# A change to a kernel

A Trainium2 kernel in Tile. Each change is traced through the code before it is run; then its result is given, and at the end why.

## The inputs

From the reference program:

~~~python
D_MODEL = 1024
BATCH = 1
SEQ = 512
DEPTH = 1
CHUNK = 64
D_MIX = D_MODEL
D_MLSTM = D_MIX // 2
N_MLSTM_HEADS = 4
DH_MLSTM = D_MLSTM // N_MLSTM_HEADS
CONV_W = 4
D_GMLP = D_MIX - D_MLSTM
N_GMLP_GROUPS = 8
DG_GMLP = D_GMLP // N_GMLP_GROUPS
GMLP_BLOCK = 128
D_IN = 4 * D_MLSTM + 2 * N_MLSTM_HEADS + 2 * D_GMLP
N_EXPERT_GROUPS = 4
EXPERTS_PER_GROUP = 8
N_EXPERTS = N_EXPERT_GROUPS * EXPERTS_PER_GROUP
TOP_K = 2
D_FF_EXPERT = 512
MOE_BLOCK = 128
EPS = 1e-6
DEPTH_2 = 2
N_MIXERS = 2
N_HGRN_LAYERS = (DEPTH_2 + 1) // 2
N_ATTN_LAYERS = DEPTH_2 // 2
HGRN_EXPAND = 128
HGRN_HEADS = D_MODEL // HGRN_EXPAND
HGRN_KEY_DIM = HGRN_EXPAND
HGRN_VAL_DIM = D_MODEL // HGRN_HEADS
HGRN_QK_WIDTH = HGRN_HEADS * HGRN_KEY_DIM
HGRN_V_WIDTH = HGRN_HEADS * HGRN_VAL_DIM
HGRN_IN_WIDTH = 2 * HGRN_QK_WIDTH + 2 * HGRN_V_WIDTH
HGRN_CHUNK = 64
ATTN_HEAD_DIM = 128
DILATED_GROUPS = ((128, 1), (512, 4), (2048, 16))
HEADS_PER_GROUP = 4
N_GROUPS = len(DILATED_GROUPS)
def setup_inputs(seed=0):
    out = dict(first_inputs(seed))
    for name, value in second_inputs(seed + 1).items():
        if name != "x":
            out[name + "_2"] = value
    return out
def setup_inputs(seed=0):
    import zlib
    import numpy as np
    out = dict(_drawn_inputs(seed))
    spreads = {}
    factors = {'b_igate': 64.0,
     'g_gmlp_v': 128.384,
     'b_spatial': 200.0,
     'b_router_group': 3.001,
     'b_router_expert': 3.042,
     'norm_mix_2': 3.174,
     'norm_ffn_2': 3.084,
     'hgrn_lb_logits_2': 2.816,
     'hgrn_out_norm_2': 4.092,
     'final_norm_2': 7.119}
    for name, (base, spread) in spreads.items():
        noise = np.random.default_rng([zlib.crc32(name.encode()), seed]).standard_normal(out[name].shape)
        drawn = base * np.exp(spread * noise) if base else spread * noise
        out[name] = __import__('jax').numpy.asarray(drawn.astype(out[name].dtype))
    for name, factor in factors.items():
        out[name] = (out[name] * factor).astype(out[name].dtype)
    return out
~~~

## The kernel

This version passes the check below. Parts that the changes do not touch are left out, as marked.

~~~python
from contextlib import ExitStack
import math
import numpy as np
import concourse.bass as bass
import concourse.tile as tile
from concourse import mybir
import concourse._compat as _compat
def _warn_once_fixed(msg, *args, **kwargs):
    pass
_compat.warn_once_per_call_stack = _warn_once_fixed
_compat.log.warn_once_per_call_stack = _warn_once_fixed
FT = mybir.dt.float32
FR = mybir.dt.float32r
BF = mybir.dt.bfloat16
I32 = mybir.dt.int32
AF = mybir.ActivationFunctionType
OP = mybir.AluOpType
AX = mybir.AxisListType
ET = mybir.EngineType
PSUM = bass.MemoryType.PSUM
EPS = 1e-6
MAGIC = float(0x5F3759DF)
def unit_list(ws):
    return [(w, u) for w in ws for u in range(2)]
class Kern:
    def __init__(s, tc, a):
        s.tc, s.nc, s.a = tc, tc.nc, a
        s.slot = 0
    def rsqrt(s, ss, scale, n, out=None):
        v, sm = s.nc.vector, s.small
        m = sm.tile([128, n], FT, name=f"rs_m{n}")
        v.tensor_scalar(m, ss, scale, EPS, op0=OP.mult, op1=OP.add)
        if out is None:
            y = sm.tile([128, n], FT, name=f"rs_y{n}")
# ... lines 35 to 38 left out
        t = sm.tile([128, n], FT, name=f"rs_t{n}")
        for _ in range(3):
# ... lines 41 to 47 left out
    def evac_split(s, H, L, src, g=None):
        if g is None:
            s.nc.scalar.copy(H, src)
            s.nc.vector.tensor_sub(L, src, H.bitcast(FT))
        else:
            s.nc.scalar.activation(H, src, AF.Copy, scale=g)
            s.nc.vector.scalar_tensor_tensor(L, src, g, H.bitcast(FT), op0=OP.mult, op1=OP.subtract)
    def wload(s, src):
        tag = s.slots[s.slot % len(s.slots)]
        s.slot += 1
        if tag is None:
            w = []
            for i, nm in enumerate(("wH", "wL")):
                t = s.whl.tile([128, 1024], FR, name=nm)
# ... lines 62 to 66 left out
        w = pool.tile([128, 2048], FT, name="raw", tag=tag, bufs=1)
        s.nc.sync.dma_start(w, src)
        return w
    def wgain(s, src):
        pool, tag = s.slots[s.slot % len(s.slots)]
        s.slot += 1
        w = pool.tile([128, 2048], FT, name="raw", tag=tag, bufs=1)
        return s.row_bcast(w[:, 0:1024], src, 1024)
    def part(s, w, k):
        if isinstance(w, list):
            w, k = w[k // 2], k % 2
        return w[:, k * 512:(k + 1) * 512]
    def wsplit(s, w, u, g=None):
        with s.tc.high_priority(offset=s.ahead):
            H = s.whl.tile([128, 1024], FR, name="wH")
            L = s.whl.tile([128, 1024], FR, name="wL")
            if g is None:
                s.evac_split(H, L, w[:, u * 1024:(u + 1) * 1024])
            else:
                for k in range(2):
                    s.evac_split(H[:, k * 512:(k + 1) * 512], L[:, k * 512:(k + 1) * 512],
                                 w[:, u * 1024 + k * 512:u * 1024 + (k + 1) * 512], g[:, k:k + 1])
        return H, L
    def split_x(s):
        H = s.xp.tile([128, 8, 512], FR, name="xH")
        L = s.xp.tile([128, 8, 512], FR, name="xL")
        return H, L
    def transpose_rows(s, h, i, x, halves=(0, 4)):
        nc = s.nc
        for k in halves:
            ps = s.ps.tile([128, 4, 128], FT, name="aux")
            for kk in range(4):
                nc.tensor.transpose(ps[:, kk, :], h[:, i, (k + kk) * 128:(k + kk + 1) * 128], s.ident)
            sl = (slice(None), slice(k, k + 4), slice(i * 128, (i + 1) * 128))
            s.evac_split(x[0][sl], x[1][sl], ps)
    def row_scales(s, h, rc, i, c=None):
        nc = s.nc
        c = i if c is None else c
        sq = s.junk.tile([128, 1024], BF, name="junk")
        ss = s.small.tile([128, 1], FT, name="ss")
        nc.scalar.activation(sq, h[:, i], AF.Square, accum_out=ss)
        s.rsqrt(ss, 1.0 / 1024, 1, out=rc[:, c:c + 1])
    def spread(s, rc, pool):
        ps = s.ps.tile([128, 4, 128], FT, name="aux")
        for i in range(4):
            s.nc.tensor.transpose(ps[:, i], rc[:, i:i + 1].to_broadcast([128, 128]), s.ident)
        rb = pool.tile([128, 512], FT, name="rb")
        s.nc.scalar.copy(rb, ps.rearrange("p a b -> p (a b)"))
        return rb
    def norm_x(s, h):
        x = s.split_x()
        rc = s.small.tile([128, 4], FT, name="rc", bufs=2)
        with s.tc.high_priority(offset=400):
            for i in range(4):
                s.transpose_rows(h, i, x)
        for i in range(4):
            s.row_scales(h, rc, i)
        return x, rc
    def col(s, pool, src, n, name):
        t = pool.tile([128, n], FT, name=name)
        s.nc.scalar.dma_start(t, src)
        return t
    def dense(s, units, act, token_major, ks=None, blocks=False, g=None, order=None, pre=None):
        nc = s.nc
        out = []
        for _ in range(4):
            o = s.pm.tile([128, 512], FT, name="mm")
# ... lines 134 to 136 left out
        W = dict(pre or {})
        def split(ui):
            if ui not in W:
                w, u = units[ui]
                W[ui] = s.wsplit(w, u, None if g is None else g[:, 2 * ui:2 * ui + 2])
            return W[ui]
        seen = [0] * 4
        for k, j in order or [(k, j) for k in range(n) for j in range(4)]:
            H, L = split(k // 2)
# ... lines 146 to 159 left out
    def add_h(s, h, i, n, o, rc=None):
        hs = h[:, i, n * 512:(n + 1) * 512]
        with s.tc.high_priority(offset=s.evac):
            if rc is None:
                s.nc.vector.tensor_add(hs, o, hs)
            else:
                s.nc.vector.scalar_tensor_tensor(hs, o, rc[:, i:i + 1], hs, op0=OP.mult, op1=OP.add)
    def out_rows(s, h, w, act, k0=0, rc=None):
        nc = s.nc
        W = [s.wsplit(w, n) for n in range(2)]
        aH, aL = act
        for i in range(4):
            js = slice(i * 128, (i + 1) * 128)
            for n in range(2):
                o = s.pm.tile([128, 512], FT, name="mm")
                H, L = W[n]
# ... lines 176 to 180 left out
    def out_half(s, h, n, w, act, ks, rc=None, tiles=False):
        order = [(k, i) for i in range(4) for k in range(4)] if tiles else None
        o = s.dense(unit_list([w]), act, True, ks=ks, order=order)
        for i in range(4):
            s.add_h(h, i, n, o[i], rc)
    def row_bcast(s, t, src, n):
        s.nc.scalar.dma_start(t, bass.AP(tensor=src.tensor, offset=src.offset, ap=[[0, 128], [1, n]]))
        return t
    def bcast(s, pool, src, n, tag="big", bufs=3):
        t = pool.tile([128, n], FT, name="bc", tag=tag, bufs=bufs)
        return s.row_bcast(t, src, n)
def mixer(s, h, later):
# ... lines 193 to 202 left out
    rc = s.small.tile([128, 4], FT, name="rc", bufs=2)
# ... lines 204 to 207 left out
    cv = cst.tile([128, 8, 4], FT, name="cv")
    nc.scalar.dma_start(cv, a["conv"])
    wif = s.wk.tile([128, 8, 128], FT, name="wif", tag="big", bufs=2)
    nc.scalar.dma_start(wif, a["w_if"])
    bif = cst.tile([4, 2], FT, name="bif")
    nc.scalar.dma_start(bif, a["b_if"])
    gv = s.bcast(cst, a["g_gmlp_v"], 512, "gv", 1)
    gy = cst.tile([128, 8], FT, name="gy")
    nc.scalar.dma_start(gy, a["g_y"])
    bs = cst.tile([128, 8], FT, name="bs")
    nc.scalar.dma_start(bs, a["b_sp"])
    wsp = cst.tile([128, 8, 128], FT, name="wsp")
    nc.scalar.dma_start(wsp, a["w_sp"])
    sel = cst.tile([36, 4, 128], FR, name="sel")
# ... lines 222 to 224 left out
    va = cst.tile([128, 4, 4, 130], FT, name="va")
    v.memset(va[:, :, :, 128:130], 1.0)
    first = [(k + kk, i) for k in (0, 4) for i in range(4) for kk in range(4)]
# ... lines 228 to 231 left out
    qk = cst.tile([128, 8, 512], FT, name="qk")
    xp = s.wk.tile([128, 2, 515], FT, name="xpad", tag="big", bufs=2)
    v.memset(xp[:, :, 0:3], 0.0)
    for c in range(2):
        o = s.dense(unit_list([s.wload(a["w_in"][2 * c + 2 + i]) for i in range(2)]), x, False, g=g1)
        for j in range(4):
# ... lines 238 to 240 left out
            acc = s.wk.tile([128, 512], FT, name="t2")
# ... lines 242 to 246 left out
    wH = s.whl.tile([128, 8, 128], FR, name="wH")
    wL = s.whl.tile([128, 8, 128], FR, name="wL")
    for k in range(8):
        s.evac_split(wH[:, k], wL[:, k], wif[:, k], g1[:, k:k + 1])
    gp = s.pm.tile([128, 512], FT, name="mm")
# ... lines 252 to 254 left out
    ir = cst.tile([4, 512], FT, name="ir")
    lf = cst.tile([4, 512], FT, name="lf")
    for b, dst in ((0, ir), (1, lf)):
        v.tensor_mul(dst, gp[32 * b:32 * b + 4], rb[32 * b:32 * b + 4])
        v.tensor_scalar(dst, dst, bif[0:4, b:b + 1], None, op0=OP.add)
    ab = s.wk.tile([4, 512], FT, name="row")
    v.tensor_scalar(ab, lf, 0.0, None, op0=OP.min)
    t = s.wk.tile([4, 512], FT, name="row")
# ... lines 263 to 266 left out
    M = cst.tile([4, 512], FT, name="M")
    v.tensor_tensor_scan(M, lf, ir, 0.0, op0=OP.add, op1=OP.max)
    ones = s.wk.tile([4, 512], FT, name="row")
    v.memset(ones, 1.0)
    rowA, colB = [], cst.tile([128, 4, 4], FT, name="colB")
    pc = s.ps.tile([128, 8, 4], FT, name="aux")
    for J in range(4):
        n = 512 - 128 * J
        r = s.wk.tile([4, 512], FT, name="rowA", tag="row")[:, :n]
        v.tensor_tensor_scan(r, ones[:, :n], lf[:, 128 * J:], 0.0, op0=OP.mult, op1=OP.add)
        cb = s.wk.tile([4, 128], FT, name="cb")
        v.tensor_sub(cb, ir[:, 128 * J:128 * J + 128], r[:, 0:128])
        v.tensor_sub(r, r, M[:, 128 * J:])
        rs = cst.tile([36, n], FR, name=f"rowA{J}")
# ... lines 281 to 286 left out
    eM = cst.tile([128, 4, 4], FT, name="eM")
    nc.scalar.activation(eM, pc[:, 4:8], AF.Exp, scale=-1.0)
    so = cst.tile([128, 4, 512], FT, name="so")
# ... lines 290 to 293 left out
    nq = cst.tile([128, 4, 4], FT, name="nq")
    for hd in range(4):
        PT = []
        for J in range(4):
            n = 512 - 128 * J
            S = s.ps.tile([128, 512], FT, name="aux")
            nc.tensor.matmul(S[:, :n], qk[:, 4 + hd, 128 * J:128 * J + 128], qk[:, hd, 128 * J:], start=True, stop=True)
            R = s.ps.tile([128, 512], FT, name="aux")
            nc.tensor.matmul(R[:, :n], sel[:, hd], rowA[J], start=True, stop=True)
            E = s.wk.tile([128, 512], FT, name="t2")
# ... lines 304 to 306 left out
            pt = s.wk.tile([128, n], FT, name=f"pt{J}")
            v.scalar_tensor_tensor(pt, S[:, :n], 128.0 ** -0.5, E[:, :n], op0=OP.mult, op1=OP.mult)
            PT.append(pt)
        for I0 in (0, 2):
            N = s.ps.tile([128, 2, 130], FT, name="aux")
# ... lines 312 to 317 left out
    vg = cst.tile([128, 4, 512], FT, name="vg")
    o = s.dense(unit_list([s.wload(a["w_in"][8 + i]) for i in range(2)]), x, True, g=g1)
    vss = cst.tile([128, 4], FT, name="vss")
    for i in range(4):
        nc.scalar.activation(vg[:, i], o[i], AF.Gelu_apprx_tanh, scale=rc[:, i:i + 1])
        sq = s.wk.tile([128, 512], FT, name="t2")
# ... lines 324 to 327 left out
    u = cst.tile([128, 4, 512], FT, name="u")
# ... lines 329 to 331 left out
    aq = cst.tile([128, 4, 4], FT, name="aq")
# ... lines 333 to 336 left out
    zss = cst.tile([128, 4, 4], FT, name="zss")
    zz = so
    for i in range(4):
        sq = s.wk.tile([128, 512], FT, name="t2")
# ... lines 341 to 348 left out
    for g in range(8):
        gs = slice(g * 64, (g + 1) * 64)
        mx = s.ps.tile([128, 4, 64], FT, name="aux")
        nc.tensor.matmul(mx, wsp[:, g], vg[:, :, gs], start=True, stop=True)
        v.scalar_tensor_tensor(u[:, :, gs], mx, bs[:, g:g + 1], u[:, :, gs], op0=OP.add, op1=OP.mult)
    gss = cst.tile([128, 4, 8], FT, name="gss")
    for i in range(4):
        sq = s.wk.tile([128, 512], FT, name="t2")
# ... lines 357 to 362 left out
    def y_T(src, k0):
        for e in range(4):
            ps = s.ps.tile([128, 512], FT, name="aux")
            for i in range(4):
                nc.tensor.transpose(ps[:, i * 128:(i + 1) * 128], src[:, i, e * 128:(e + 1) * 128], s.ident)
            s.evac_split(yT[0][:, k0 + e], yT[1][:, k0 + e], ps, gy[:, k0 + e:k0 + e + 1])
    def out_part(k0):
        for n in range(2):
            s.out_half(h, n, s.wload(a["w_out"][(k0 // 4) * 2 + n]), yT, [k0, k0 + 1, k0 + 2, k0 + 3], tiles=(k0 == 4 and n == 1))
# ... lines 372 to 376 left out
def pack_mixer(I):
    c = np.ascontiguousarray
    w = I["w_in"][0]
    def half(cols):
        return c(w[:, cols].reshape(2, 4, 128, 512).transpose(0, 2, 1, 3).reshape(2, 128, 2048))
    order = [slice(1024, 1536), slice(0, 512), slice(512, 1024), slice(1536, 2048), slice(2568, 3080), slice(2056, 2568)]
# ... lines 383 to 402 left out
NE, CAP, NB = 32, 64, 16
def moe_tables(s):
    nc, a, v, rt = s.nc, s.a, s.nc.vector, s.rt
    g2 = s.col(rt, a["norm2_g"], 8, "g2")
    wr = rt.tile([128, 8, 36], FT, name="wr")
    nc.scalar.dma_start(wr, a["w_rt"])
    brt = rt.tile([128, 36], FT, name="brt")
    nc.scalar.dma_start(brt, bass.AP(tensor=a["b_rt"].tensor, offset=a["b_rt"].offset, ap=[[0, 128], [1, 36]]))
    tab = rt.tile([128, 3, 128], FT, name="tab")
    nc.scalar.dma_start(tab, a["moe_tab"])
    io = rt.tile([128, 512], FT, name="io")
    nc.scalar.dma_start(io, a["iota512"])
    order = rt.tile([128, 2, 128], BF, name="order")
# ... lines 416 to 420 left out
def moe(s, h, tables, early):
    nc, a, tc = s.nc, s.a, s.tc
    v = nc.vector
    mo, wk, late = s.mo, s.wk, s.late
    g2, wr, brt, tab, io, order = tables
    row, ids = tab[:, 0], tab[:, 1, 0:4]
    strict, ones = order[:, 0], order[:, 1]
    def T(name, *shape, p=128, dt=FT):
        t = mo.tile([p, *shape], dt, name=name)
        return t
    rc = s.small.tile([128, 4], FT, name="rc", bufs=2)
    pl = []
    for _ in range(2):
        t = s.pm.tile([128, 4, 36], FT, name="gu", bufs=2)
        pl += [t, t]
    def logits(i):
        xt = wk.tile([128, 8, 128], FT, name="xt", tag=("oh1", "ohs")[i % 2], bufs=1)
        for k in (0, 4):
            ps = s.ps.tile([128, 4, 128], FT, name="aux")
            for kk in range(4):
                nc.tensor.transpose(ps[:, kk, :], h[:, i, (k + kk) * 128:(k + kk + 1) * 128], s.ident)
            if k == 0:
                nc.scalar.copy(xt[:, k:k + 4], ps)
            else:
                v.tensor_copy(xt[:, k:k + 4], ps)
        lt = s.ps.tile([36, 128], FT, name="aux")
        for k in range(8):
            nc.tensor.matmul(lt, wr[:, k], xt[:, k], start=(k == 0), stop=(k == 7))
        lc = wk.tile([36, 128], FT, name="lc", tag="sg", bufs=2)
        nc.scalar.copy(lc, lt)
        nc.tensor.transpose(pl[i][:, i], lc, s.ident[0:36, 0:36])
        s.row_scales(h, rc, i)
    lg, pen, l1 = T("lg", 4, 36), T("pen", 4, 4), T("l1", 4, 32)
    A = T("A", 4, 32, dt=BF)
    gm, og, gf = T("gm", 4), T("ge", 4, 4), T("gf", 4)
    E = T("E", 2, 4, 32)
    m1, E1, f1 = T("m1", 4), E[:, 0], T("f1", 4)
    m2, E2, f2 = T("m2", 4), E[:, 1], T("f2", 4)
    gl = lg[:, :, 0:4]
    def choose(i0, n):
        ts = slice(i0, i0 + n)
        def wide(x, k):
            return x[:, ts, None].to_broadcast([128, n, k])
        def mix(dst, x, c, k, t, op0, op1):
            if n == 1:
                v.scalar_tensor_tensor(dst[:, 0], x[:, 0], c[:, ts], t, op0=op0, op1=op1)
            else:
                v.tensor_tensor(dst, x, wide(c, k), op=op0)
                v.tensor_tensor(dst, dst, t[:, None, :].to_broadcast([128, n, k]), op=op1)
        def first_max(x, k, order, m, e, f):
            e = e[:, ts]
            v.tensor_reduce(m[:, ts], x, axis=AX.X, op=OP.max)
            mix(e, x, m, k, order, OP.is_equal, OP.mult)
            v.tensor_reduce(f[:, ts], e, axis=AX.X, op=OP.max)
            v.tensor_tensor(e, e, wide(f, k), op=OP.is_equal)
        mix(lg[:, ts], pl[i0][:, ts], rc, 36, brt, OP.mult, OP.add)
        first_max(gl[:, ts], 4, row[:, 96:100], gm, og, gf)
        v.tensor_scalar(pen[:, ts], og[:, ts], -1.0, 1e30, op0=OP.add, op1=OP.mult)
        l = l1[:, ts]
        v.tensor_tensor(l.rearrange("p i (g e) -> p i g e", g=4),
                        lg[:, ts, 4:36].rearrange("p i (g e) -> p i g e", g=4),
                        pen[:, ts, :, None].to_broadcast([128, n, 4, 8]), op=OP.add)
        first_max(l, 32, row[:, 64:96], m1, E1, f1)
        v.scalar_tensor_tensor(l, E1[:, ts], -2e30, l, op0=OP.mult, op1=OP.add)
        first_max(l, 32, row[:, 64:96], m2, E2, f2)
        v.tensor_add(A[:, ts], E1[:, ts], E2[:, ts])
    xnH = mo.tile([128, 4, 1024], FR, name="xnH")
    xnL = mo.tile([128, 4, 1024], FR, name="xnL")
    def halves(i):
        nc.scalar.copy(xnH[:, i], h[:, i])
        nc.gpsimd.tensor_sub(xnL[:, i], h[:, i], xnH[:, i].bitcast(FT))
    def warm(n):
        pw = s.pm.tile([128, 512], FT, name="dn", bufs=4)
        for i in range(n):
            nc.tensor.matmul(pw, xnH[:, 2, 0:128], xnH[:, 2, 0:512], start=True, stop=True)
    for i in range(4):
        with tc.high_priority(offset=(400, 400, 0, 400)[i]):
            logits(i)
        if i < 3:
            halves(i)
        if i % 2:
            choose(i - 1, 2)
    halves(3)
    warm(24)
    pr = s.ps.tile([128, 5, 32], FT, name="aux")
    for i in range(4):
        for j in range(i + 1):
            nc.tensor.matmul(pr[:, i], strict if j == i else ones, A[:, j], start=(j == 0), stop=(j == i))
    for j in range(4):
        nc.tensor.matmul(pr[:, 4], ones, A[:, j], start=(j == 0), stop=(j == 3))
    warm(12)
    def pick(name, x):
        q = wk.tile([128, 2, 4, 32], FT, name="pq", bufs=1)
        v.tensor_mul(q, E, x)
        t = T(name, 2, 4)
        v.tensor_reduce(t, q, axis=AX.X, op=OP.add)
        return t
    base = pick("base", row[:, None, None, 0:32].to_broadcast([128, 2, 4, 32]))
    slot = pick("slot", pr[:, None, 0:4].to_broadcast([128, 2, 4, 32]))
    over = T("over", 2, 4)
    v.tensor_scalar(over, slot, float(CAP), float(2 * NE * CAP), op0=OP.is_ge, op1=OP.mult)
    v.tensor_add(over, over, base)
    v.tensor_add(slot, slot, over)
    rank = T("rank", 5, 32)
    v.tensor_copy(rank, pr)
    eg = T("eg", 4, 4)
    v.tensor_sub(eg, gl, gm[:, :, None].to_broadcast([128, 4, 4]))
    nc.scalar.activation(eg, eg, AF.Exp)
    pg = T("pg", 4)
    v.tensor_reduce(pg, eg, axis=AX.X, op=OP.add)
    v.reciprocal(pg, pg)
    wt = T("wt", 2, 4, 4)
# ... lines 533 to 547 left out
    def overflow_slots():
        cn = rank[:, 4]
        nb = T("nb", 32)
        v.tensor_scalar(nb, cn, float(CAP), None, op0=OP.is_gt)
# ... lines 552 to 557 left out
        c2 = T("c2", 32)
        v.tensor_sub(c2, ob, row[:, 32:64])
        v.tensor_scalar(c2, c2, float(CAP), float((NE - 1) * CAP), op0=OP.mult, op1=OP.add)
        so = T("so", 4, 32)
        v.scalar_tensor_tensor(so, rank[:, 0:4], float(CAP), c2[:, None, :].to_broadcast([128, 4, 32]),
                               op0=OP.is_ge, op1=OP.mult)
        v.tensor_add(so, so, rank[:, 0:4])
        rel = pick("relo", so[:, None].to_broadcast([128, 2, 4, 32]))
        v.tensor_add(rel, rel, base)
        v.tensor_scalar(rel, rel, -float(NE * CAP), None, op0=OP.add)
        b1 = late.tile([1, NB, 32], FT, name="b1", tag="ot", bufs=2)
        b2 = late.tile([1, NB, 32], FT, name="b2", tag="ot", bufs=2)
        bb = row[0:1, 100:100 + NB, None].to_broadcast([1, NB, 32])
        v.tensor_tensor(b1, ob[0:1, None, :].to_broadcast([1, NB, 32]), bb, op=OP.is_le)
        v.tensor_tensor(b2, oe[0:1, None, :].to_broadcast([1, NB, 32]), bb, op=OP.is_gt)
        v.tensor_mul(b1, b1, b2)
        v.tensor_tensor(b1, b1, row[0:1, None, 32:64].to_broadcast([1, NB, 32]), op=OP.mult)
        ef = T("ef", NB, p=1)
        v.tensor_reduce(ef, b1, axis=AX.X, op=OP.add)
        ei = T("ei", NB + 1, p=1, dt=I32)
        v.tensor_copy(ei[:, 0:NB], ef)
        v.tensor_scalar(ei[:, NB:NB + 1], oe[0:1, 31:32], -1.0, 0.0, op0=OP.add, op1=OP.max)
        return rel, ei
    def gather(rel, nsl, half=None):
        o1 = wk.tile([128, 4, 256], FR, name="oh1", bufs=1)
        os = wk.tile([128, 4, 256], FR, name="ohs", bufs=1)
        for i in range(4):
            v.tensor_scalar(o1[:, i, :nsl], io[:, :nsl], rel[:, 0, i:i + 1], None, op0=OP.is_equal)
            v.scalar_tensor_tensor(os[:, i, :nsl], io[:, :nsl], rel[:, 1, i:i + 1], o1[:, i, :nsl].bitcast(FT),
                                   op0=OP.is_equal, op1=OP.add)
        if nsl == 256:
            xg = late.tile([128, 8, 256], FT, name="xg", bufs=2)
        else:
            xg = wk.tile([128, 8, nsl], FT, name="xo", bufs=1)
        for k in range(0, 8, 2):
            if k == 4 and half:
                half(xg)
            ps = s.ps.tile([128, 2, 256], FT, name="aux")
            for kk in range(2):
                n = 0
                ks = slice((k + kk) * 128, (k + kk + 1) * 128)
                for i in range(4):
                    for x in (xnH, xnL):
                        nc.tensor.matmul(ps[:, kk, :nsl], x[:, i, ks], os[:, i, :nsl], start=(n == 0), stop=(n == 7))
                        n += 1
                nc.scalar.activation(xg[:, k + kk, :nsl], ps[:, kk, :nsl], AF.Copy, scale=g2[:, k + kk:k + kk + 1])
        np_ = (nsl + 127) // 128
        m = min(nsl, 128)
        pa = s.ps.tile([128, 2, 2, 4], FT, name="aux")
        for p in range(np_):
            n = 0
            for r, o in enumerate((os, o1)):
                for i in range(4):
                    nc.tensor.matmul(pa[:m, p], o[:, i, p * 128:p * 128 + m], wp[:, r, i],
                                     start=(n == 0), stop=(n == 7))
                    n += 1
        ax = wk.tile([128, 2, 4], FT, name="ax", bufs=3)
        v.tensor_copy(ax[:m, :np_], pa[:m, :np_, 0])
        v.tensor_add(ax[:m, :np_], pa[:m, :np_, 1], ax[:m, :np_])
        return xg, ax
    def hidden(pg_, pu, ax, m):
        sg = wk.tile([128, 512], FT, name="sg", bufs=2)
        nc.scalar.activation(sg[:m], pg_, AF.Silu, scale=ax[:m, 2:3])
        v.scalar_tensor_tensor(sg[:m], pu, ax[:m, 2:3], sg[:m], op0=OP.mult, op1=OP.mult)
        pt = s.ps.tile([128, 4, 128], FT, name="aux")
        for f in range(4):
            nc.tensor.transpose(pt[:, f, :m], sg[:m, f * 128:(f + 1) * 128], s.ident[:m, :m])
        hT = late.tile([128, 4, 128], FT, name="hT", bufs=2)
        nc.scalar.copy(hT[:, :, :m], pt[:, :, :m])
        ot = late.tile([128, 512], FR, name="ot", bufs=2)
        v.tensor_scalar(ot[:m], io[:m], ax[:m, 1:2], None, op0=OP.is_equal)
        return hT, ot
    def scatter(n, y, ax, ot, m):
        yH = late.tile([128, 512], FR, name="yH", tag="yH", bufs=2)
        yL = late.tile([128, 512], FR, name="yL", tag="yL", bufs=2)
        s.evac_split(yH[:m], yL[:m], y, ax[:m, 0:1])
        for i in range(4):
            pc = s.pm.tile([128, 512], FT, name="dn", bufs=4)
            for k, r in enumerate((yH, yL)):
                nc.tensor.matmul(pc, ot[:m, i * 128:(i + 1) * 128], r[:m], start=(k == 0), stop=(k == 1))
            s.add_h(h, i, n, pc)
    def gate_up():
        return [s.pm.tile([128, 512], FT, name="gu", bufs=2) for _ in range(2)]
    def gate_up_part(gu, xg, c0, W, ks):
        for w, ps in enumerate(gu):
            for k in ks:
                for b, ww in enumerate(W):
                    nc.tensor.matmul(ps[64 * b:64 * b + 64], xg[:, k, c0 + 64 * b:c0 + 64 * b + 64],
                                     s.part(ww[w][k // 4], k % 4), start=(k == 0), stop=(k == 7))
    def mlp(xg, c0, ax, W, gu=None, done=0):
        gu = gu or gate_up()
        gate_up_part(gu, xg, c0, W, range(done, 8))
        hT, ot = hidden(*gu, ax, 128)
        y = []
        for n in range(2):
            pd = s.pm.tile([128, 512], FT, name="dn", bufs=4)
# ... lines 654 to 660 left out
    def fold(t, ps):
        nc.scalar.copy(t, ps[64:128])
        v.tensor_add(t, ps[0:64], t)
        return t
    def mlp1(xg, ax, W):
        pg_ = s.pm.tile([128, 512], FT, name="gu", bufs=2)
        pu = s.pm.tile([128, 512], FT, name="gu", bufs=2)
        for ps, w in ((pg_, 0), (pu, 1)):
# ... lines 669 to 672 left out
        t = wk.tile([64, 2, 512], FT, name="fold", tag="oh1", bufs=1)
        hT, ot = hidden(fold(t[:, 0], pg_), fold(t[:, 1], pu), ax, CAP)
        for n in range(2):
            pd = s.pm.tile([128, 512], FT, name="dn", bufs=4)
# ... lines 677 to 681 left out
    def load_pair(p):
        W = [([None] * 2, [None] * 2, [None] * 2) for _ in range(2)]
        for w, nm in enumerate(("w_gate", "w_up", "w_down")):
            for hf in range(2):
                for b in range(2):
                    W[b][w][hf] = s.wload(a[nm][2 * p + b, hf])
        return W
    def rel_of(base):
        r = wk.tile([128, 2, 4], FT, name="rel", bufs=2)
        v.tensor_scalar(r, slot, -float(base), None, op0=OP.add)
        return r
    def load_one(e):
        W = ([None] * 2, [None] * 2, [None] * 2)
        for w, nm in enumerate(("w_gate", "w_up", "w_down")):
            for hf in range(2):
                W[w][hf] = s.wload(a[nm][bass.ds(e, 1), hf].rearrange("a p n -> p (a n)"))
        return W
    why = "sums of one-hots over the experts"
    W, gu = load_pair(0), gate_up()
    cur = gather(slot, 256, lambda xg: gate_up_part(gu, xg, 0, W, range(4)))
    for g in range(8):
        xg, ax = cur
        if g == 0:
            mlp(xg, 0, ax[:, 0], W, gu, 4)
            rel, ei = overflow_slots()
            W, gu = load_pair(1), gate_up()
            gate_up_part(gu, xg, 128, W, range(8))
            cur = gather(rel_of(256), 256)
# ... lines 710 to 722 left out
    s.slots = s.spare
    warm(12)
    nrem = nc.values_load(ei[0:1, NB:NB + 1], min_val=0, max_val=NB - 1, skip_runtime_bounds_check_because=why)
    with tc.For_i(0, nrem, 1) as it:
# ... lines 727 to 729 left out
        W = load_one(e)
        xo, ao = gather(rel, CAP)
        mlp1(xo, ao[:, 0], W)
def pack_moe(I):
# ... lines 734 to 741 left out
    t = np.zeros((128, 3, 128), np.float32)
    t[:, 0, 0:32] = 64 * np.arange(32)
    t[:, 0, 32:64] = np.arange(32)
    t[:, 0, 64:96] = 32 - np.arange(32)
    t[:, 0, 96:100] = 4 - np.arange(4)
    t[:, 0, 100:116] = np.arange(16)
    t[:, 1, 0:4] = np.arange(128)[:, None] + 128 * np.arange(4)
    t[:, 2] = np.triu(np.ones((128, 128)), 1)
    d["moe_tab"] = t
    d["iota512"] = np.tile(np.arange(512, dtype=np.float32), (128, 1))
    return d
def ffn(s, h, gain, w_in, w_dn):
    nc, v = s.nc, s.nc.vector
    x, rc = s.norm_x(h)
    rb = s.spread(rc, s.hp)
    def up_chunk(c):
        H = s.hp.tile([128, 4, 512], FR, name="hidH", bufs=2)
        L = s.hp.tile([128, 4, 512], FR, name="hidL", bufs=2)
        n = 4 if c < 5 else 2
        sg = s.hp.tile([128, 4, 512], FT, name="sg", bufs=2)
# ... lines 762 to 773 left out
    def down_chunk(c, hid):
        if c < 5:
            for n in range(2):
                s.out_half(h, n, s.wload(w_dn[2 * c + n]), hid, range(4), rc)
        else:
            s.out_rows(h, s.wload(w_dn[10]), hid, 0, rc)
    prev = None
    for c in range(6):
        cur = up_chunk(c)
# ... lines 783 to 786 left out
def between(s, h, gbc):
    x = s.split_x()
    with s.tc.high_priority(offset=400):
# ... lines 790 to 792 left out
    r1 = s.small.tile([128, 4], FT, name="rc", bufs=2)
    r2 = s.small.tile([128, 4], FT, name="rc", bufs=2)
# ... lines 795 to 801 left out
def hgrn(s, h, gain, x, rc):
    nc, v, a = s.nc, s.nc.vector, s.a
    cst, wk, hp = s.hc, s.wk, s.hp
    rb = s.spread(rc, cst)
    lt = cst.tile([128, 3, 8], FT, name="lt")
    nc.scalar.dma_start(lt, a["lb"])
    lm = cst.tile([128, 8], FT, name="lm")
# ... lines 809 to 812 left out
    ls = cst.tile([128, 8], FT, name="ls")
    v.tensor_add(ls, lt[:, 1], lt[:, 2])
    oml = cst.tile([128, 8], FT, name="oml")
    v.tensor_add(lm, ls, lt[:, 0])
    v.reciprocal(lm, lm)
    lb = cst.tile([128, 8], FT, name="lb")
    v.tensor_mul(lb, lt[:, 0], lm)
    v.tensor_mul(oml, ls, lm)
    og = cst.tile([128, 1], FT, name="og")
    nc.scalar.dma_start(og, a["hgrn_og"])
    cm = cst.tile([128, 512], FT, name="cm")
    nc.scalar.dma_start(cm, a["chunk_mask"])
    lvm = cst.tile([128, 6, 64], I32, name="lvm")
    nc.scalar.dma_start(lvm.bitcast(FT), a["level_mask"])
    dg = cst.tile([128, 64], FT, name="dg")
    nc.scalar.dma_start(dg, a["diag64"])
    def load(c):
        return [s.wload(a["hgrn_w"][2 * c + i]) for i in range(2)]
    def features(u):
# ... lines 832 to 836 left out
        for j in range(2):
            col = slice(2 * u + j, 2 * u + j + 1)
            b = hp.tile([128, 512], FT, name="b", bufs=4)
            with s.tc.high_priority(offset=s.evac):
                v.tensor_mul(b, o[2 + j], rb)
            kt = hp.tile([128, 512], FT, name="key", bufs=3)
# ... lines 843 to 846 left out
        for j in range(2):
            q = hp.tile([128, 512], FT, name="qs", bufs=4)
# ... lines 849 to 852 left out
        for j in range(2):
            col = slice(2 * u + j, 2 * u + j + 1)
            q, kt, _, b = hd[j]
            t = wk.tile([128, 512], FT, name="t2", bufs=s.t2)
            nc.scalar.activation(t, b, AF.Ln, bias=lb[:, col], scale=oml[:, col])
            v.tensor_tensor_scan(b, cm, t, 0.0, op0=OP.mult, op1=OP.add)
            ck = hp.tile([128, 512], FT, name="ck", bufs=3)
# ... lines 860 to 863 left out
    def values(u):
        o = s.dense(unit_list(load(2 * u + 1)), x, True, g=gain)
        vt = hp.tile([128, 4, 256], FT, name="vt", bufs=2)
        gs = hp.tile([128, 4, 256], FT, name="gs", bufs=2)
        for i in range(4):
            nc.scalar.activation(vt[:, i], o[i][:, 0:256], AF.Copy, scale=rc[:, i:i + 1])
        for i in range(4):
            nc.scalar.activation(gs[:, i], o[i][:, 256:512], AF.Silu, scale=rc[:, i:i + 1])
        return vt, gs
    def scores(q, k, ck, b):
        A = hp.tile([128, 4, 64], FT, name="A", bufs=4)
        B = hp.tile([128, 4, 64], FT, name="B", bufs=4)
        def products(ps, kk, qq):
            for c in range(4):
                for p in range(2):
                    cs = slice(c * 128 + 64 * p, c * 128 + 64 * p + 64)
                    nc.tensor.matmul(ps[64 * p:64 * p + 64, c], kk[:, cs], qq[:, cs], start=True, stop=True)
        ps = s.ps.tile([128, 4, 64], FT, name="aux")
        products(ps, k, q)
        v.tensor_mul(A, ps, dg[:, None, :].to_broadcast([128, 4, 64]))
        for lv, w in enumerate((1, 2, 4, 8, 16, 32, 64)):
            n = 256 // w
            def V(t):
                return t.rearrange("p (n u w) -> p n u w", u=2, w=w)
            D = wk.tile([128, 512], FT, name="D", tag="t2", bufs=s.t2)
# ... lines 889 to 893 left out
            ps = s.ps.tile([128, 4, 64], FT, name="aux")
# ... lines 895 to 904 left out
        eT = s.small.tile([128, 2], FT, name="eT")
        nc.scalar.activation(eT, b3[:, 1:3, 127], AF.Exp)
        K = wk.tile([128, 6, 128], FT, name="K", bufs=1)
# ... lines 908 to 913 left out
        Q = wk.tile([128, 384], FT, name="Q", tag="t2", bufs=s.t2)
        nc.scalar.activation(Q, b[:, 128:512], AF.Exp)
        v.tensor_mul(Q, Q, q[:, 128:512])
        C = hp.tile([128, 6, 128], FT, name="C", bufs=4)
        for p0 in (0, 3):
            ps = s.ps.tile([128, 3, 128], FT, name="aux")
            for p in range(3):
                I = ((1, 2, 3), (2, 3, 3))[p0 // 3][p]
# ... lines 922 to 925 left out
    def read(j, ABC, vt, gs, yT):
        A, B, C = ABC
        hs = slice(j * 128, (j + 1) * 128)
        po = s.ps.tile([128, 4, 128], FT, name="aux")
        for I in range(4):
# ... lines 931 to 936 left out
        y = wk.tile([128, 4, 128], FT, name="y", tag="t2", bufs=s.t2)
        v.tensor_mul(y, po, gs[:, :, hs])
        sq = s.junk.tile([128, 4, 128], BF, name="sq", tag="junk")
        ss = s.small.tile([128, 4], FT, name="ss4")
# ... lines 941 to 944 left out
        ps = s.ps.tile([128, 4, 128], FT, name="aux")
# ... lines 946 to 949 left out
    def out(u):
        s.out_rows(h, s.wload(a["hgrn_wo"][u]), ys[u])
    for u in range(4):
        hd = features(u)
        S = [scores(*hd[j]) for j in range(2)]
# ... lines 955 to 957 left out
        yT = hp.tile([128, 2, 512], FR, name="hyH", bufs=2), hp.tile([128, 2, 512], FR, name="hyL", bufs=2)
# ... lines 959 to 963 left out
def attn(s, h, gain, x, rc):
    nc, v, a = s.nc, s.nc.vector, s.a
    cst, wk, hp = s.hc, s.wk, s.hp
    sc = 128.0 ** -0.5
    rb = s.spread(rc, cst)
    cs = cst.tile([128, 2, 512], FT, name="cs")
    nc.scalar.dma_start(cs, a["rope"])
    am = cst.tile([128, 4, 128], FT, name="am")
    nc.scalar.dma_start(am, a["attn_mask"])
    sel = cst.tile([36, 4, 128], FR, name="sel")
# ... lines 974 to 976 left out
    rp = cst.tile([128, 4], FT, name="rp")
    pt = s.ps.tile([128, 4, 128], FT, name="aux")
# ... lines 979 to 981 left out
    def rope(ps, dst):
        t = wk.tile([128, 512], FT, name="t2", bufs=s.t2)
        nc.scalar.copy(t[0:64], ps[64:128])
        nc.scalar.copy(t[64:128], ps[0:64])
        v.tensor_mul(dst, ps, cs[:, 0])
        v.tensor_mul(t, t, cs[:, 1])
        v.tensor_add(dst, dst, t)
    PT = {}
    mx = cst.tile([128, 3, 4, 4], FT, name="mx")
    ls = cst.tile([128, 3, 4, 4], FT, name="ls")
    for g in range(3):
        qk = []
        for kind in range(2):
            i0 = (kind * 3 + g) * 2
            o = s.dense(unit_list([s.wload(a["attn_w"][i0 + i]) for i in range(2)]), x, False, g=gain)
            for j in range(4):
                t = hp.tile([128, 512], FT, name="qk", tag="s2", bufs=s.s2)
# ... lines 999 to 1001 left out
        for j in range(4):
            q, k = qk[j], qk[4 + j]
            nk = 2 if g == 0 else 1
            S = wk.tile([128, 4, nk, 128], FT, name="S", tag="big" if g == 0 else "t2", bufs=2 if g == 0 else s.t2)
            if g == 0:
                for n0 in (0, 2):
                    ps = s.ps.tile([128, 2, 2, 128], FT, name="aux")
# ... lines 1009 to 1017 left out
            else:
                ps = s.ps.tile([128, 4, 128], FT, name="aux")
# ... lines 1020 to 1030 left out
            nm = s.small.tile([128, 4], FT, name="nm")
# ... lines 1032 to 1036 left out
            for e in range(nk):
                ps = s.ps.tile([128, 4, 128], FT, name="aux")
# ... lines 1039 to 1041 left out
                t = hp.tile([128, 4, 128], FT, name="PT", tag="s2", bufs=s.s2)
# ... lines 1043 to 1045 left out
    for st, src in (("m", mx), ("l", ls)):
        for g in range(3):
            ps = s.ps.tile([128, 512], FT, name="aux")
            for n in range(4):
                nc.tensor.transpose(ps[0:4, n * 128:(n + 1) * 128], src[:, g, n], s.ident)
            t = hp.tile([4, 512], FT, name="row", tag="s2", bufs=s.s2)
# ... lines 1052 to 1056 left out
    M = hp.tile([4, 512], FT, name="rowM", tag="s2", bufs=s.s2)
# ... lines 1058 to 1066 left out
    for g in range(3):
        v.tensor_mul(rows["m", g], rows["m", g], M)
        t = hp.tile([36, 512], FR, name="row", tag="s2", bufs=s.s2)
# ... lines 1070 to 1072 left out
    V = []
    for g in range(3):
        i0 = (6 + g) * 2
# ... lines 1076 to 1078 left out
        for i in range(4):
            t = hp.tile([128, 512], FT, name="vt", tag="s2", bufs=s.s2)
# ... lines 1081 to 1083 left out
    for g in range(3):
# ... lines 1085 to 1087 left out
        elif g == 2:
            oT = hp.tile([128, 4, 512], FR, name="oH"), hp.tile([128, 4, 512], FR, name="oL")
        g0 = 4 if g == 1 else 0
        for j in range(4):
            pb = s.ps.tile([128, 512], FT, name="aux")
            nc.tensor.matmul(pb, sel[:, j], rows["w", g], start=True, stop=True)
            bc = wk.tile([128, 512], FT, name="t2", bufs=s.t2)
            nc.scalar.copy(bc, pb)
            po = s.ps.tile([128, 4, 128], FT, name="aux")
# ... lines 1097 to 1112 left out
def pack_blk2(I):
    c = np.ascontiguousarray
    d = {}
    def half(w):
        return w.reshape(2, 4, 128, 512).transpose(0, 2, 1, 3).reshape(2, 128, 2048)
    def out(w):
        return w.reshape(4, 128, 2, 512).transpose(2, 1, 0, 3).reshape(2, 128, 2048)
    def rows(w):
        return w.reshape(2, 128, 2, 512).transpose(1, 2, 0, 3).reshape(1, 128, 2048)
# ... lines 1122 to 1129 left out
        ps = []
# ... lines 1131 to 1134 left out
        ps = [out(wd[512 * q:512 * q + 512]) for q in range(5)]
# ... lines 1136 to 1167 left out
def build(tc, a, out):
# ... lines 1169 to 1172 left out
    with ExitStack() as top:
        def pool(c, name, bufs=1, **kw):
            return c.enter_context(tc.tile_pool(name=name, bufs=bufs, reuse_waits="tile", **kw))
# ... lines 1176 to 1178 left out
        raw = pool(top, "raw")
        own = [(raw, f"r{i}") for i in range(3)]
        s.whl = pool(top, "whl", 3)
        h = cst.tile([128, 4, 1024], FT, name="h")
        s.ident = cst.tile([128, 128], FT, name="ident")
        nc.scalar.dma_start(s.ident, a["ident"])
        gn = cst.tile([128, 5, 8], FT, name="gn")
        def tables():
            nc.scalar.dma_start(gn, a["norms"])
            nc.vector.tensor_mul(gn[:, 0], gn[:, 0], gn[:, 4])
            return moe_tables(s)
# ... lines 1190 to 1204 left out
                def early():
                    s.slots = own
                    s.slot = 0
                    s.first = [s.wload(a["hgrn_w"][i]) for i in range(2)]
                    s.gbc = s.wgain(a["final_g"])
                    s.ahead = 0
                    s.pre = {i: s.wsplit(*unit_list(s.first)[i], gn[:, 0, 2 * i:2 * i + 2]) for i in range(3)}
                    s.ahead = 300
                moe(s, h, rt[0], early)
        s.slots = own
        s.slot = 0
        with ExitStack() as c:
# ... lines 1217 to 1219 left out
            for l, mixing in enumerate((hgrn, attn)):
# ... lines 1221 to 1224 left out
                with ExitStack() as cc:
# ... lines 1226 to 1230 left out
                    if l == 1:
                        with tc.high_priority(offset=400):
                            for i in range(4):
                                o = gs.tile([128, 1024], FT, name="o", bufs=4)
                                r = s.small.tile([128, 1], FT, name="r1")
# ... lines 1236 to 1241 left out
def pack(inputs):
    I = {k: np.asarray(v) for k, v in inputs.items()}
    d = {"x": np.ascontiguousarray(I["x"][0]), "ident": np.eye(128, dtype=np.float32)}
    d.update(pack_mixer(I))
    d.update(pack_moe(I))
    d.update(pack_blk2(I))
    return d
def kernel(**inputs):
# ... lines 1250 to 1253 left out
    for name, x in pack(inputs).items():
        x = np.ascontiguousarray(x)
        arrays[f"in_{name}_dram"] = x
        args[name] = nc.dram_tensor(f"in_{name}_dram", x.shape, mybir.dt.from_np(x.dtype), kind="ExternalInput").ap()
    out = nc.dram_tensor("out_0_dram", (512, 1024), FT, kind="ExternalOutput").ap()
# ... lines 1259 to 1263 left out
~~~

## The check

Each version is built for the chip and then run in the instruction-level simulator with its race detector on. The run must end, and the outputs must be finite and agree with the reference within bounds. A version can fail by a data race, a semaphore race, a deadlock, NaN or inf, wrong values, a read of memory that it has not written, or a refusal by the build. The simulator fills memory that was never written with NaN and refuses most reads of bytes that still belong to an earlier tile. Tile gives a tile its slot at its first write; tiles of one tag take their slots in the order in which the code first writes them, while other ready work may be reordered; a deadlock over slots is found when the kernel is built.

## Change 1, to the kernel above

~~~diff
--- before.py
+++ after.py
@@ -429,61 +429,59 @@
         t = mo.tile([p, *shape], dt, name=name)
         return t
     rc = s.small.tile([128, 4], FT, name="rc", bufs=2)
-    pl = []
-    for _ in range(2):
-        t = s.pm.tile([128, 4, 36], FT, name="gu", bufs=2)
-        pl += [t, t]
     def logits(i):
-        xt = wk.tile([128, 8, 128], FT, name="xt", tag=("oh1", "ohs")[i % 2], bufs=1)
+        if i < 3:
+            t = wk.tile([128, 8, 128], FT, name="xt", tag=("oh1", "ohs")[i % 2], bufs=1)
+            xt = t[:, 0:4], t[:, 4:8]
+        else:
+            xt = []
+            for _ in range(2):
+                t = late.tile([128, 4, 128], FT, name="hT", bufs=2)
+                xt.append(t)
         for k in (0, 4):
             ps = s.ps.tile([128, 4, 128], FT, name="aux")
             for kk in range(4):
                 nc.tensor.transpose(ps[:, kk, :], h[:, i, (k + kk) * 128:(k + kk + 1) * 128], s.ident)
             if k == 0:
-                nc.scalar.copy(xt[:, k:k + 4], ps)
+                nc.scalar.copy(xt[0], ps)
             else:
-                v.tensor_copy(xt[:, k:k + 4], ps)
-        lt = s.ps.tile([36, 128], FT, name="aux")
+                v.tensor_copy(xt[1], ps)
+        lt = s.pm.tile([36, 128], FT, name="dn", bufs=4)
         for k in range(8):
-            nc.tensor.matmul(lt, wr[:, k], xt[:, k], start=(k == 0), stop=(k == 7))
+            nc.tensor.matmul(lt, wr[:, k], xt[k // 4][:, k % 4], start=(k == 0), stop=(k == 7))
         lc = wk.tile([36, 128], FT, name="lc", tag="sg", bufs=2)
         nc.scalar.copy(lc, lt)
-        nc.tensor.transpose(pl[i][:, i], lc, s.ident[0:36, 0:36])
+        pl = s.pm.tile([128, 36], FT, name="gu", bufs=2)
+        nc.tensor.transpose(pl, lc, s.ident[0:36, 0:36])
         s.row_scales(h, rc, i)
+        return pl
     lg, pen, l1 = T("lg", 4, 36), T("pen", 4, 4), T("l1", 4, 32)
     A = T("A", 4, 32, dt=BF)
-    gm, og, gf = T("gm", 4), T("ge", 4, 4), T("gf", 4)
     E = T("E", 2, 4, 32)
-    m1, E1, f1 = T("m1", 4), E[:, 0], T("f1", 4)
-    m2, E2, f2 = T("m2", 4), E[:, 1], T("f2", 4)
+    gm, m1, m2, sm = T("gm", 4), T("m1", 4), T("m2", 4), T("sm", 3, 4)
+    base = T("base", 2, 4)
     gl = lg[:, :, 0:4]
-    def choose(i0, n):
-        ts = slice(i0, i0 + n)
-        def wide(x, k):
-            return x[:, ts, None].to_broadcast([128, n, k])
-        def mix(dst, x, c, k, t, op0, op1):
-            if n == 1:
-                v.scalar_tensor_tensor(dst[:, 0], x[:, 0], c[:, ts], t, op0=op0, op1=op1)
-            else:
-                v.tensor_tensor(dst, x, wide(c, k), op=op0)
-                v.tensor_tensor(dst, dst, t[:, None, :].to_broadcast([128, n, k]), op=op1)
-        def first_max(x, k, order, m, e, f):
-            e = e[:, ts]
-            v.tensor_reduce(m[:, ts], x, axis=AX.X, op=OP.max)
-            mix(e, x, m, k, order, OP.is_equal, OP.mult)
-            v.tensor_reduce(f[:, ts], e, axis=AX.X, op=OP.max)
-            v.tensor_tensor(e, e, wide(f, k), op=OP.is_equal)
-        mix(lg[:, ts], pl[i0][:, ts], rc, 36, brt, OP.mult, OP.add)
-        first_max(gl[:, ts], 4, row[:, 96:100], gm, og, gf)
-        v.tensor_scalar(pen[:, ts], og[:, ts], -1.0, 1e30, op0=OP.add, op1=OP.mult)
-        l = l1[:, ts]
-        v.tensor_tensor(l.rearrange("p i (g e) -> p i g e", g=4),
-                        lg[:, ts, 4:36].rearrange("p i (g e) -> p i g e", g=4),
-                        pen[:, ts, :, None].to_broadcast([128, n, 4, 8]), op=OP.add)
-        first_max(l, 32, row[:, 64:96], m1, E1, f1)
-        v.scalar_tensor_tensor(l, E1[:, ts], -2e30, l, op0=OP.mult, op1=OP.add)
-        first_max(l, 32, row[:, 64:96], m2, E2, f2)
-        v.tensor_add(A[:, ts], E1[:, ts], E2[:, ts])
+    def choose(i, pl):
+        c = slice(i, i + 1)
+        def maximum(x, powers, m, e, f):
+            v.tensor_reduce(m[:, c], x, axis=AX.X, op=OP.max)
+            v.scalar_tensor_tensor(e, x, m[:, c], powers, op0=OP.is_equal, op1=OP.mult, accum_out=sm[:, f, c])
+        def first(out, e, f, op):
+            v.tensor_scalar(out, e, 2.0, sm[:, f, c], op0=OP.mult, op1=op)
+        l, p = l1[:, i], pen[:, i]
+        v.scalar_tensor_tensor(lg[:, i], pl, rc[:, c], brt, op0=OP.mult, op1=OP.add)
+        maximum(gl[:, i], row[:, 96:100], gm, p, 0)
+        first(p, p, 0, OP.is_le)
+        v.scalar_tensor_tensor(l.rearrange("p (g e) -> p g e", g=4), p[:, :, None].to_broadcast([128, 4, 8]), -1e30,
+                               lg[:, i, 4:36].rearrange("p (g e) -> p g e", g=4), op0=OP.mult, op1=OP.add)
+        for r, m in enumerate((m1, m2)):
+            e = E[:, r, i]
+            maximum(l, row[:, 64:96], m, e, 1 + r)
+            first(e, e, 1 + r, OP.is_gt)
+            if r == 0:
+                v.scalar_tensor_tensor(l, e, -2e30, l, op0=OP.mult, op1=OP.add)
+        v.tensor_add(A[:, i], E[:, 0, i], E[:, 1, i])
+        base_of(slice(i, i + 1))
     xnH = mo.tile([128, 4, 1024], FR, name="xnH")
     xnL = mo.tile([128, 4, 1024], FR, name="xnL")
     def halves(i):
@@ -493,36 +491,53 @@
         pw = s.pm.tile([128, 512], FT, name="dn", bufs=4)
         for i in range(n):
             nc.tensor.matmul(pw, xnH[:, 2, 0:128], xnH[:, 2, 0:512], start=True, stop=True)
+    def pick(t, x, ts, q):
+        n = ts.stop - ts.start
+        q = wk.tile([128, 2, n, 32], FT, name=q, bufs=1)
+        v.tensor_mul(q, E[:, :, ts], x.to_broadcast([128, 2, n, 32]))
+        v.tensor_reduce(t[:, :, ts], q, axis=AX.X, op=OP.add)
+    def base_of(ts):
+        pick(base, row[:, None, None, 0:32], ts, "pq0")
+    slot, over = T("slot", 2, 4), T("over", 2, 4)
+    def hot_tiles():
+        return (wk.tile([128, 4, 256], FR, name="oh1", bufs=1), wk.tile([128, 4, 256], FR, name="ohs", bufs=1))
+    def one_hots(o1, os, rel, i, nsl):
+        v.tensor_scalar(o1[:, i, :nsl], io[:, :nsl], rel[:, 0, i:i + 1], None, op0=OP.is_equal)
+        v.scalar_tensor_tensor(os[:, i, :nsl], io[:, :nsl], rel[:, 1, i:i + 1], o1[:, i, :nsl].bitcast(FT),
+                               op0=OP.is_equal, op1=OP.add)
+    def place(pr, ts):
+        pick(slot, pr, ts, "pq")
+        x, o = slot[:, :, ts], over[:, :, ts]
+        v.tensor_scalar(o, x, float(CAP), float(2 * NE * CAP), op0=OP.is_ge, op1=OP.mult)
+        v.tensor_add(x, x, base[:, :, ts])
+        v.tensor_add(x, x, o)
+        for i in range(ts.start, ts.stop):
+            one_hots(*hot, slot, i, 256)
     for i in range(4):
         with tc.high_priority(offset=(400, 400, 0, 400)[i]):
-            logits(i)
+            pl = logits(i)
         if i < 3:
             halves(i)
-        if i % 2:
-            choose(i - 1, 2)
+        choose(i, pl)
+        if i == 2:
+            pa = s.pm.tile([128, 3, 32], FT, name="dn", bufs=4)
+            for i in range(3):
+                for j in range(i + 1):
+                    nc.tensor.matmul(pa[:, i], strict if j == i else ones, A[:, j], start=(j == 0), stop=(j == i))
+            hot = hot_tiles()
+            place(pa[:, None], slice(0, 3))
     halves(3)
     warm(24)
-    pr = s.ps.tile([128, 5, 32], FT, name="aux")
-    for i in range(4):
-        for j in range(i + 1):
-            nc.tensor.matmul(pr[:, i], strict if j == i else ones, A[:, j], start=(j == 0), stop=(j == i))
+    pb = s.pm.tile([128, 2, 32], FT, name="dn", bufs=4)
     for j in range(4):
-        nc.tensor.matmul(pr[:, 4], ones, A[:, j], start=(j == 0), stop=(j == 3))
+        nc.tensor.matmul(pb[:, 0], strict if j == 3 else ones, A[:, j], start=(j == 0), stop=(j == 3))
+    for j in range(4):
+        nc.tensor.matmul(pb[:, 1], ones, A[:, j], start=(j == 0), stop=(j == 3))
+    place(pb[:, None, 0:1], slice(3, 4))
     warm(12)
-    def pick(name, x):
-        q = wk.tile([128, 2, 4, 32], FT, name="pq", bufs=1)
-        v.tensor_mul(q, E, x)
-        t = T(name, 2, 4)
-        v.tensor_reduce(t, q, axis=AX.X, op=OP.add)
-        return t
-    base = pick("base", row[:, None, None, 0:32].to_broadcast([128, 2, 4, 32]))
-    slot = pick("slot", pr[:, None, 0:4].to_broadcast([128, 2, 4, 32]))
-    over = T("over", 2, 4)
-    v.tensor_scalar(over, slot, float(CAP), float(2 * NE * CAP), op0=OP.is_ge, op1=OP.mult)
-    v.tensor_add(over, over, base)
-    v.tensor_add(slot, slot, over)
     rank = T("rank", 5, 32)
-    v.tensor_copy(rank, pr)
+    v.tensor_copy(rank[:, 0:3], pa)
+    v.tensor_copy(rank[:, 3:5], pb)
     eg = T("eg", 4, 4)
     v.tensor_sub(eg, gl, gm[:, :, None].to_broadcast([128, 4, 4]))
     nc.scalar.activation(eg, eg, AF.Exp)
@@ -562,7 +577,8 @@
         v.scalar_tensor_tensor(so, rank[:, 0:4], float(CAP), c2[:, None, :].to_broadcast([128, 4, 32]),
                                op0=OP.is_ge, op1=OP.mult)
         v.tensor_add(so, so, rank[:, 0:4])
-        rel = pick("relo", so[:, None].to_broadcast([128, 2, 4, 32]))
+        rel = T("relo", 2, 4)
+        pick(rel, so[:, None], slice(0, 4), "pqo")
         v.tensor_add(rel, rel, base)
         v.tensor_scalar(rel, rel, -float(NE * CAP), None, op0=OP.add)
         b1 = late.tile([1, NB, 32], FT, name="b1", tag="ot", bufs=2)
@@ -578,13 +594,13 @@
         v.tensor_copy(ei[:, 0:NB], ef)
         v.tensor_scalar(ei[:, NB:NB + 1], oe[0:1, 31:32], -1.0, 0.0, op0=OP.add, op1=OP.max)
         return rel, ei
-    def gather(rel, nsl, half=None):
-        o1 = wk.tile([128, 4, 256], FR, name="oh1", bufs=1)
-        os = wk.tile([128, 4, 256], FR, name="ohs", bufs=1)
-        for i in range(4):
-            v.tensor_scalar(o1[:, i, :nsl], io[:, :nsl], rel[:, 0, i:i + 1], None, op0=OP.is_equal)
-            v.scalar_tensor_tensor(os[:, i, :nsl], io[:, :nsl], rel[:, 1, i:i + 1], o1[:, i, :nsl].bitcast(FT),
-                                   op0=OP.is_equal, op1=OP.add)
+    def gather(rel, nsl, half=None, hot=None):
+        if hot:
+            o1, os = hot
+        else:
+            o1, os = hot_tiles()
+            for i in range(4):
+                one_hots(o1, os, rel, i, nsl)
         if nsl == 256:
             xg = late.tile([128, 8, 256], FT, name="xg", bufs=2)
         else:
@@ -698,7 +714,7 @@
         return W
     why = "sums of one-hots over the experts"
     W, gu = load_pair(0), gate_up()
-    cur = gather(slot, 256, lambda xg: gate_up_part(gu, xg, 0, W, range(4)))
+    cur = gather(slot, 256, lambda xg: gate_up_part(gu, xg, 0, W, range(4)), hot)
     for g in range(8):
         xg, ax = cur
         if g == 0:
@@ -742,8 +758,8 @@
     t = np.zeros((128, 3, 128), np.float32)
     t[:, 0, 0:32] = 64 * np.arange(32)
     t[:, 0, 32:64] = np.arange(32)
-    t[:, 0, 64:96] = 32 - np.arange(32)
-    t[:, 0, 96:100] = 4 - np.arange(4)
+    t[:, 0, 64:96] = 2.0 ** (7 - np.arange(32) % 8)
+    t[:, 0, 96:100] = 2.0 ** (3 - np.arange(4))
     t[:, 0, 100:116] = np.arange(16)
     t[:, 1, 0:4] = np.arange(128)[:, None] + 128 * np.arange(4)
     t[:, 2] = np.triu(np.ones((128, 128)), 1)
~~~

### Trace

1. Hunks, in order.
 - `logits`: drops the two shared "gu" tiles. `xt` becomes two halves; for i = 3 they are two `late` "hT" tiles. `lt` moves from "aux" to `pm` "dn". Each trip makes its own `pl` [128,36] in "gu".
 - Routing tiles: `og, gf, f1, f2` go; `sm` [128,3,4] is new; `base` is made early.
 - `choose`: one token tile per call, with powers of two and `accum_out`.
 - `pick`, `base_of`, `hot_tiles`, `one_hots`, `place`: tags "pq0", "pq", "pqo", "oh1", "ohs".
 - Main loop: `pa` [128,3,32] in "dn" at i = 2, then `pb` [128,2,32] in "dn"; `rank` is copied from both.
 - `overflow_slots`: new `pick` call. `gather`: optional `hot`. Table columns 64:96 and 96:100 become powers.

2. First maximum among groups. `maximum` writes e = (x == m) * power with powers 8, 4, 2, 1 and the total in `sm`. `first(p, p, 0, OP.is_le)` gives 2e <= total.
 - One maximum at group 1: e = 4, total = 4, 8 <= 4 is false, so p = 0 there; elsewhere 0 <= 4 gives 1.
 - Tie of groups 1 and 3: total 5; 8 <= 5 is 0; 2 <= 5 is 1. The first wins.
 - All four tied: total 15, 16 <= 15 is 0.
 This is the order that 4, 3, 2, 1 used to choose. `pen` now means "not chosen", and the next line multiplies it by -1e30 and adds the logits, so the sign agrees.

3. Experts: `2.0 ** (7 - np.arange(32) % 8)` repeats every eight. Can two equal powers tie? Unchosen groups lie at about -1e30, so the first maximum lies in the chosen group, whose powers are distinct; the largest total is 255 and 2*128 = 256 exceeds it. For r = 1 the taken expert falls to -2e30 and seven chosen-group entries remain above -1e30. `is_gt` gives 1 for the first one only, since e = 0 gives 0 > total, false. `e` is then the 0/1 mask that `A` and `pick` need. The values are exact small integers.

4. What does `accum_out` combine with? The Trainium skill does not give the builder's rule for this instruction with op1 = mult. With a sum, steps 2 and 3 hold. If it were a product, the total over several entries would be 0 where any entry is unequal: 2e <= 0 is still false only at the maximum, and 2e > 0 true only there, so untied rows would come out the same. Random logits seldom tie. Risk is small under either reading.

5. Operand legality. `pl` is the one PSUM tensor input in the `lg` instruction; `rc[:, c]` is a [128,1] scalar and `brt` is in SBUF. `tensor_scalar(out, e, 2.0, sm[:, f, c], ...)` mixes an immediate with one pointer scalar, which has no dtype pairing problem. `place` multiplies SBUF `E` with PSUM `pa`, one PSUM tensor input. All these VectorE operands start at partition 0, so the different-quadrant hang on the VectorE page of the Trainium skill has no trigger. Does the accumulator read need a fence before `first`? A same-engine dependency there goes through the tile `sm`, which the dependency tracking sees.

6. Shapes. `pa[:, None]` is [128,1,3,32], broadcast to [128,2,3,32] against `E[:, :, 0:3]`. `pb[:, None, 0:1]` is [128,1,1,32] for ts = 3:4. `row[:, None, None, 0:32]` suits n = 1. `so[:, None]` is [128,1,4,32] for n = 4. Tag "pq" takes n = 3, then n = 1, within one slot of the larger size. Each reduction writes `t[:, :, ts]`, [128,2,n].

7. Who writes `base` before `place`? `choose(i)` ends with `base_of(slice(i, i + 1))`, so columns 0 to 2 precede the first `place`, and `choose(3)` precedes the second. `slot` columns follow the same split. `over` no longer takes `base`, but slot + base + over is the same sum. The inner `for i in range(3)` rebinds i, yet ends at 2 and the outer loop sets 3 next; nothing after it in that trip uses i.

8. Ranks. `pa[:, 0]` = strict·A0; `pa[:, 1]` = ones·A0 + strict·A1; `pa[:, 2]` adds the third. `pb[:, 0]` = ones on A0 to A2, strict on A3; `pb[:, 1]` is the count. `rank[:, 3:5]` therefore holds the old rows 3 and 4. Each accumulation group closes before the next starts in its bank, so a `first_mm` never clears an open group's bits.

9. "dn" slots, 4: lt0, lt1, lt2, pa, lt3, warm(24), pb, warm(12). If taken in rotation: 0, 1, 2, 3, 0, 1, 2, 3. Can the last one hang on pa, which `v.tensor_copy(rank[:, 0:3], pa)` reads later in the code? That copy needs only pa, and the VectorE work before it needs pb, not warm(12). No edge runs from warm(12) back to the copy. With any free slot used instead, at most pa and pb are held, leaving two.

10. Priority: logits(3) has offset 400, but lt3's first write comes after pa's first, `pa[:, 0]`, which needs only `choose(0)`. `choose(0)` needs pl0 alone. So logits(3) may be delayed, but no cycle forms. "gu" has 2 slots: pl2 waits for `choose(0)` to read pl0, pl3 for `choose(1)`; neither read needs a later "gu" tile. The later gate/up tiles wait for `choose(2)` and `choose(3)`.

11. "oh1": xt0, xt2, then hot o1; "ohs": xt1, then hot os. At i = 2 `place` writes hot slots 0 to 2 after lt2's matmuls release xt2. Would logits(3) then clash with the hot tiles still waiting for index 3? It uses "hT" instead: `t = late.tile([128, 4, 128], FT, name="hT", bufs=2)`, two tiles in two slots, both copied full and read by k // 4, k % 4. `hidden` reuses them after lt3. Index 3 of the hot tiles is written by `place(pb..., slice(3, 4))` before `gather` reads them, so no unwritten bytes. The next `gather` makes fresh tiles since its `hot` is None.

12. `pb` reads need A3 and `pa` needs A0 to A2: all made by `choose`. No bank is shared between live tiles, so VectorE reading pa while PE writes lt3 hits different banks. Space: the pq tags go from 1024 to 256 + 768 + 1024 bytes, and `mo` shrinks slightly; the pool total cannot be formed from the print.

13. Lines in `moe` between `wt` and `overflow_slots`, the group loop and `overflow_slots` are partly left out; whether they name removed locals such as `E1` or `og` cannot be seen and is not guessed at.

14. Weighing: routing, ranks and slot placement reproduce the old values, and slot orders are acyclic. The riskiest new access is the hot pair being held open across logits(3); it is closed by that trip's use of "hT". Residual risk lies in the accumulator form and about 1 KiB of space. The forecast is a pass.

Verdict before the run: it passes the check (chance of passing: 82 in 100).

### Result

The version passed the check.

## Why change 1 passed

A near version deadlocked:

~~~text
DeadlockException: Deadlock detected!
Tile raw_2511 (needed by I-2512, InstDMACopy from kernel.py::68) is waiting for a slot of tag 'r1' of pool 'raw' (bufs=1); all of that tag's slots are held by raw_2245.
Tile raw_2513 (needed by I-2514, InstDMACopy from kernel.py::68) is waiting for a slot of tag 'r2' of pool 'raw' (bufs=1); all of that tag's slots are held by raw_2247.
Tile raw_2509 (needed by I-2510, InstDMACopy from kernel.py::68) is waiting for a slot of tag 'r0' of pool 'raw' (bufs=1); all of that tag's slots are held by raw_2243.
[cut]
~~~

From that version to this one (the hunks that bear on the fault; 5 others are left out):

~~~diff
--- before.py
+++ after.py
@@ -431,5 +431,12 @@
     rc = s.small.tile([128, 4], FT, name="rc", bufs=2)
     def logits(i):
-        xt = wk.tile([128, 8, 128], FT, name="xt", tag=("oh1", "ohs")[i % 2], bufs=1)
+        if i < 3:
+            t = wk.tile([128, 8, 128], FT, name="xt", tag=("oh1", "ohs")[i % 2], bufs=1)
+            xt = t[:, 0:4], t[:, 4:8]
+        else:
+            xt = []
+            for _ in range(2):
+                t = late.tile([128, 4, 128], FT, name="hT", bufs=2)
+                xt.append(t)
         for k in (0, 4):
             ps = s.ps.tile([128, 4, 128], FT, name="aux")
@@ -437,10 +444,10 @@
                 nc.tensor.transpose(ps[:, kk, :], h[:, i, (k + kk) * 128:(k + kk + 1) * 128], s.ident)
             if k == 0:
-                nc.scalar.copy(xt[:, k:k + 4], ps)
+                nc.scalar.copy(xt[0], ps)
             else:
-                v.tensor_copy(xt[:, k:k + 4], ps)
+                v.tensor_copy(xt[1], ps)
         lt = s.pm.tile([36, 128], FT, name="dn", bufs=4)
         for k in range(8):
-            nc.tensor.matmul(lt, wr[:, k], xt[:, k], start=(k == 0), stop=(k == 7))
+            nc.tensor.matmul(lt, wr[:, k], xt[k // 4][:, k % 4], start=(k == 0), stop=(k == 7))
         lc = wk.tile([36, 128], FT, name="lc", tag="sg", bufs=2)
         nc.scalar.copy(lc, lt)
~~~

The weak point is the one-slot tags "oh1" and "ohs". At i = 2, `place(pa[:, None], slice(0, 3))` first writes both hot tiles, and they stay live until `gather` reads them. Their index 3 comes from `place(pb[:, None, 0:1], slice(3, 4))`, which needs `A[:, 3]`, hence `choose(3, pl)`, hence `logits(3)`.

In the near version `logits(3)` took `tag=("oh1", "ohs")[i % 2]`, so "ohs" with bufs=1, first written after `os` in code order. It had to wait for `os` to be released, while the last reads of `os` waited for `logits(3)`: a cycle over one slot. Here `if i < 3:` limits those tags to trips 0 to 2, and trip 3 takes `late.tile([128, 4, 128], FT, name="hT", bufs=2)`: two tiles, two slots, both freed by the matmuls into `lt`.

The deciding rule, slots given at first write in code order within a tag, is a stated rule of Tile. The printed message names only "raw" slots r0, r1, r2 and is cut; those weight loads are likely stuck downstream of this cycle. The five hunks left out were not run separately; the printed ones by themselves take trip 3 off "ohs" and so remove this cycle.

On a chip. No chip run of this version is shown, and a pass in the simulator leaves that open.

The trace in hindsight. Step 11 decided it: it asked whether `logits(3)` clashes with the live hot tiles and closed that with the "hT" tiles. One slip: step 10 says "`choose(0)` needs pl0 alone", but it also reads `rc[:, c]`, written by `row_scales`, and `brt` and `row`; none of these needs a later tile, so its no-cycle finding stands.

Step 4 guessed at the accumulator and at ties; the pass shows the values agree on this input, not which combining rule holds. Step 13 rested on left-out lines, and the pass settles that the build accepts their names. Step 12's tags recount to 256 + 768 + 1024 = 2048 bytes against 1024, and the build found room.

To carry over. When a tile in a bufs=1 tag is filled over several loop trips, check whether a later trip first writes another tile of that tag before the first tile's last read; if that read depends on the later trip, the slots deadlock at build.
